# Sums of squares for the post-mix and post-FFN RMS norms accumulated tile by tile during the output projection and the last down projection

A Trainium2 kernel in raw Bass, reviewed for correctness before it was run.

## The reference

~~~python
import jax, jax.numpy as jnp
from jax import lax
import numpy as np
D_MODEL = 2048
BATCH = 1
SEQ = 256
DEPTH = 1
DEC_BATCH = 8
DEC_SEQ = 8
PAST_LEN = 2048
PAGE_SIZE = 128
MIX_WIDTH = D_MODEL // 2
RWKV_HEAD_DIM = 64
RWKV_HEADS = MIX_WIDTH // RWKV_HEAD_DIM
DECAY_RANK = 64
AAA_RANK = 64
GATE_RANK = 128
SGU_CHUNK = 128
SGU_GROUPS = 8
SGU_GROUP_DIM = MIX_WIDTH // SGU_GROUPS
XATTN_HEADS = 4
XATTN_HEAD_DIM = MIX_WIDTH // XATTN_HEADS
MEM_LEN = 256
N_BRANCH = 3
D_FF = 11 * D_MODEL // 4
CONV_WIDTH = 3
RMS_EPS = 1e-6
LN_EPS = 1e-5
GN_EPS = 64e-5
N_SHIFT = 3 * MIX_WIDTH + DECAY_RANK + AAA_RANK + GATE_RANK
N_IN = N_SHIFT + 2 * MIX_WIDTH + MIX_WIDTH + N_BRANCH * D_MODEL
kernel_name = 'rwkv7_sgu_memxattn_gated_hybrid_step'
def rmsnorm(x, g):
    xf = x.astype(jnp.float32)
    y = xf * lax.rsqrt(jnp.mean(xf * xf, axis=-1, keepdims=True) + RMS_EPS)
    return (y * g.astype(jnp.float32)).astype(x.dtype)
def rwkv7_mix(rw, wkv0, w0, w_decay, a0, w_aaa, w_gate, k_k, k_a, r_k, lnx_w, lnx_b):
    f32 = jnp.float32
    B, T, _ = rw.shape
    W = MIX_WIDTH
    r, k, v, xw, xa, xg = jnp.split(rw.astype(f32), [W, 2 * W, 3 * W, 3 * W + DECAY_RANK, 3 * W + DECAY_RANK + AAA_RANK], axis=-1)
    w_log = -jax.nn.softplus(-(w0.astype(f32) + jnp.tanh(xw) @ w_decay.astype(f32))) - 0.5
    decay = jnp.exp(-jnp.exp(w_log))
    a = jax.nn.sigmoid(a0.astype(f32) + xa @ w_aaa.astype(f32))
    g = jax.nn.sigmoid(xg) @ w_gate.astype(f32)
    kk = k * k_k.astype(f32)
    k = k * (1.0 + (a - 1.0) * k_a.astype(f32))
    heads = lambda t: t.reshape(B, T, RWKV_HEADS, RWKV_HEAD_DIM)
    kk = heads(kk)
    kk = kk / jnp.maximum(jnp.sqrt(jnp.sum(kk * kk, axis=-1, keepdims=True)), 1e-12)
    r_h, k_h, v_h, w_h, a_h = heads(r), heads(k), heads(v), heads(decay), heads(a)
    a_vec = -kk
    b_vec = kk * a_h
    def step(S, inp):
        r_t, w_t, k_t, v_t, av_t, bv_t = inp
        sa = jnp.einsum('bhvk,bhk->bhv', S, av_t)
        S = S * w_t[:, :, None, :] + sa[..., None] * bv_t[:, :, None, :] + v_t[..., None] * k_t[:, :, None, :]
        return S, jnp.einsum('bhvk,bhk->bhv', S, r_t)
    seq = tuple(jnp.moveaxis(t, 1, 0) for t in (r_h, w_h, k_h, v_h, a_vec, b_vec))
    S, ys = lax.scan(step, wkv0.astype(f32), seq)
    y = jnp.moveaxis(ys, 0, 1)
    mu = jnp.mean(y, axis=-1, keepdims=True)
    var = jnp.mean(jnp.square(y - mu), axis=-1, keepdims=True)
    yn = ((y - mu) * lax.rsqrt(var + GN_EPS)).reshape(B, T, W) * lnx_w.astype(f32) + lnx_b.astype(f32)
    bonus = jnp.sum(r_h * k_h * r_k.astype(f32), axis=-1, keepdims=True) * v_h
    out = (yn + bonus.reshape(B, T, W)) * g
    return out.astype(rw.dtype), S.astype(wkv0.dtype)
def sgu_mix(gu, gv, sgu_g, sgu_b, w_s, b_s):
    B, T, W = gv.shape
    u = jax.nn.gelu(gu)
    vf = jax.nn.gelu(gv).astype(jnp.float32)
    mu = jnp.mean(vf, axis=-1, keepdims=True)
    var = jnp.mean(jnp.square(vf - mu), axis=-1, keepdims=True)
    v = (((vf - mu) * lax.rsqrt(var + LN_EPS)) * sgu_g.astype(jnp.float32) + sgu_b.astype(jnp.float32)).astype(gv.dtype)
    n_chunks = -(-T // SGU_CHUNK)
    pad = n_chunks * SGU_CHUNK - T
    vp = jnp.pad(v, ((0, 0), (0, pad), (0, 0))).reshape(B, n_chunks, SGU_CHUNK, SGU_GROUPS, SGU_GROUP_DIM)
    tril = jnp.tril(jnp.ones((SGU_CHUNK, SGU_CHUNK), dtype=bool))
    ws = jnp.where(tril, w_s, jnp.zeros_like(w_s))
    s = jnp.einsum('gts,bnsgc->bntgc', ws, vp) + jnp.transpose(b_s)[None, None, :, :, None]
    s = s.reshape(B, n_chunks * SGU_CHUNK, W)[:, :T]
    return u * s, v
def memory_kv(mem, g_mem, w_mem_k, w_mem_v):
    B, M, _ = mem.shape
    mn = rmsnorm(mem, g_mem)
    k = (mn @ w_mem_k).reshape(B, M, XATTN_HEADS, XATTN_HEAD_DIM)
    v = (mn @ w_mem_v).reshape(B, M, XATTN_HEADS, XATTN_HEAD_DIM)
    return k, v
def mem_xattn(q, mem_k, mem_v):
    B, T, _ = q.shape
    qh = q.reshape(B, T, XATTN_HEADS, XATTN_HEAD_DIM)
    s = jnp.einsum('bthd,bmhd->bhtm', qh, mem_k).astype(jnp.float32) * (XATTN_HEAD_DIM ** -0.5)
    pr = jax.nn.softmax(s, axis=-1).astype(q.dtype)
    return jnp.einsum('bhtm,bmhd->bthd', pr, mem_v).reshape(B, T, MIX_WIDTH)
def conv_ffn(h, conv_prev, w_up, conv_w, conv_b, w_down):
    T = h.shape[1]
    up = h @ w_up
    ext = jnp.concatenate([conv_prev.astype(up.dtype), up], axis=1)
    conv = conv_b + sum(conv_w[j] * ext[:, j:j + T] for j in range(CONV_WIDTH))
    gate, val = jnp.split(conv, 2, axis=-1)
    out = (jax.nn.gelu(gate) * val) @ w_down
    return out, ext[:, -(CONV_WIDTH - 1):]
def layer(x, shift_prev, wkv0, mem_k, mem_v, conv_prev, p):
    B, T, _ = x.shape
    xn = rmsnorm(x, p['g_pre_mix'])
    proj = xn @ p['w_in']
    W = MIX_WIDTH
    rw, gu, gv, q, gt = jnp.split(proj, [N_SHIFT, N_SHIFT + W, N_SHIFT + 2 * W, N_SHIFT + 3 * W], axis=-1)
    prev = jnp.concatenate([shift_prev[:, None, :].astype(rw.dtype), rw[:, :-1]], axis=1)
    rw_s = rw + p['mu_shift'] * (prev - rw)
    a_out, wkv_new = rwkv7_mix(rw_s, wkv0, p['w0'], p['w_decay'], p['a0'], p['w_aaa'], p['w_gate'],
                               p['k_k'], p['k_a'], p['r_k'], p['lnx_w'], p['lnx_b'])
    b_out, v_rows = sgu_mix(gu, gv, p['sgu_g'], p['sgu_b'], p['w_s'], p['b_s'])
    c_out = mem_xattn(q, mem_k, mem_v)
    branches = jnp.stack([a_out, b_out, c_out], axis=2)
    br = jnp.einsum('btnw,nwd->btnd', branches, p['w_branch'])
    gates = jax.nn.sigmoid(gt.reshape(B, T, N_BRANCH, D_MODEL))
    mix = jnp.sum(gates * br, axis=2) @ p['w_out']
    h = x + rmsnorm(mix, p['g_post_mix'])
    f, conv_new = conv_ffn(rmsnorm(h, p['g_pre_ffn']), conv_prev, p['w_up'], p['conv_w'], p['conv_b'], p['w_down'])
    y = h + rmsnorm(f, p['g_post_ffn'])
    return y, rw[:, -1], wkv_new, v_rows, conv_new
def setup_inputs(seed: int = 0) -> dict:
    key = jax.random.key(seed)
    ks = iter(jax.random.split(key, 48))
    f32 = jnp.float32
    L, D, W, F2 = DEPTH, D_MODEL, MIX_WIDTH, 2 * D_FF
    nrm = lambda shape, s: jax.random.normal(next(ks), shape, f32) * s
    gain = lambda shape: 1.0 + nrm(shape, 0.05)
    return {
        'x_prompt': nrm((BATCH, SEQ, D), 1.0),
        'x_sample': nrm((DEC_BATCH, DEC_SEQ, D), 1.0),
        'mem_prompt': nrm((BATCH, MEM_LEN, D), 1.0),
        'state_wkv': nrm((L, DEC_BATCH, RWKV_HEADS, RWKV_HEAD_DIM, RWKV_HEAD_DIM), 0.3),
        'state_shift': nrm((L, DEC_BATCH, N_SHIFT), 1.0),
        'cache_mem_k': nrm((L, DEC_BATCH, MEM_LEN, XATTN_HEADS, XATTN_HEAD_DIM), 1.0),
        'cache_mem_v': nrm((L, DEC_BATCH, MEM_LEN, XATTN_HEADS, XATTN_HEAD_DIM), 1.0),
        'state_ffn_conv': nrm((L, DEC_BATCH, CONV_WIDTH - 1, F2), 1.0),
        'g_pre_mix': gain((L, D)),
        'w_in': nrm((L, D, N_IN), D ** -0.5),
        'mu_shift': jax.random.uniform(next(ks), (L, N_SHIFT), f32),
        'w0': jax.random.uniform(next(ks), (L, W), f32, -5.0, -0.5),
        'w_decay': nrm((L, DECAY_RANK, W), DECAY_RANK ** -0.5),
        'a0': nrm((L, W), 0.5),
        'w_aaa': nrm((L, AAA_RANK, W), AAA_RANK ** -0.5),
        'w_gate': nrm((L, GATE_RANK, W), GATE_RANK ** -0.5),
        'k_k': 0.85 + nrm((L, W), 0.05),
        'k_a': gain((L, W)),
        'r_k': nrm((L, RWKV_HEADS, RWKV_HEAD_DIM), 0.1),
        'lnx_w': gain((L, W)),
        'lnx_b': nrm((L, W), 0.02),
        'sgu_g': gain((L, W)),
        'sgu_b': nrm((L, W), 0.02),
        'w_s': nrm((L, SGU_GROUPS, SGU_CHUNK, SGU_CHUNK), SGU_CHUNK ** -0.5),
        'b_s': 1.0 + nrm((L, SGU_GROUPS, SGU_CHUNK), 0.1),
        'g_mem': gain((L, D)),
        'w_mem_k': nrm((L, D, W), D ** -0.5),
        'w_mem_v': nrm((L, D, W), D ** -0.5),
        'w_branch': nrm((L, N_BRANCH, W, D), W ** -0.5),
        'w_out': nrm((L, D, D), D ** -0.5),
        'g_post_mix': gain((L, D)),
        'g_pre_ffn': gain((L, D)),
        'w_up': nrm((L, D, F2), D ** -0.5),
        'conv_w': nrm((L, CONV_WIDTH, F2), CONV_WIDTH ** -0.5),
        'conv_b': nrm((L, F2), 0.02),
        'w_down': nrm((L, D_FF, D), D_FF ** -0.5),
        'g_post_ffn': gain((L, D)),
    }
def reference(x_prompt, x_sample, mem_prompt, state_wkv, state_shift, cache_mem_k, cache_mem_v, state_ffn_conv,
              g_pre_mix, w_in, mu_shift, w0, w_decay, a0, w_aaa, w_gate, k_k, k_a, r_k, lnx_w, lnx_b,
              sgu_g, sgu_b, w_s, b_s, g_mem, w_mem_k, w_mem_v, w_branch, w_out, g_post_mix, g_pre_ffn,
              w_up, conv_w, conv_b, w_down, g_post_ffn):
    y_p, y_s = x_prompt, x_sample
    B = x_prompt.shape[0]
    wkv_p_l, sh_p_l, mk_p_l, mv_p_l, cv_p_l = [], [], [], [], []
    wkv_s_l, sh_s_l, vr_s_l, cv_s_l = [], [], [], []
    for l in range(DEPTH):
        p = dict(g_pre_mix=g_pre_mix[l], w_in=w_in[l], mu_shift=mu_shift[l], w0=w0[l], w_decay=w_decay[l],
                 a0=a0[l], w_aaa=w_aaa[l], w_gate=w_gate[l], k_k=k_k[l], k_a=k_a[l], r_k=r_k[l],
                 lnx_w=lnx_w[l], lnx_b=lnx_b[l], sgu_g=sgu_g[l], sgu_b=sgu_b[l], w_s=w_s[l], b_s=b_s[l],
                 w_branch=w_branch[l], w_out=w_out[l], g_post_mix=g_post_mix[l], g_pre_ffn=g_pre_ffn[l],
                 w_up=w_up[l], conv_w=conv_w[l], conv_b=conv_b[l], w_down=w_down[l], g_post_ffn=g_post_ffn[l])
        mk_p, mv_p = memory_kv(mem_prompt, g_mem[l], w_mem_k[l], w_mem_v[l])
        shift0 = jnp.zeros((B, N_SHIFT), x_prompt.dtype)
        wkv0 = jnp.zeros((B, RWKV_HEADS, RWKV_HEAD_DIM, RWKV_HEAD_DIM), x_prompt.dtype)
        conv0 = jnp.zeros((B, CONV_WIDTH - 1, 2 * D_FF), x_prompt.dtype)
        y_p, sh_p, wkv_p, _, cv_p = layer(y_p, shift0, wkv0, mk_p, mv_p, conv0, p)
        y_s, sh_s, wkv_s, vr_s, cv_s = layer(y_s, state_shift[l], state_wkv[l], cache_mem_k[l], cache_mem_v[l],
                                             state_ffn_conv[l], p)
        wkv_p_l.append(wkv_p); sh_p_l.append(sh_p); mk_p_l.append(mk_p); mv_p_l.append(mv_p); cv_p_l.append(cv_p)
        wkv_s_l.append(wkv_s); sh_s_l.append(sh_s); vr_s_l.append(vr_s); cv_s_l.append(cv_s)
    new_wkv_prompt = jnp.stack(wkv_p_l)
    new_shift_prompt = jnp.stack(sh_p_l)
    new_mem_k_prompt = jnp.stack(mk_p_l)
    new_mem_v_prompt = jnp.stack(mv_p_l)
    new_ffn_conv_prompt = jnp.stack(cv_p_l)
    new_wkv_sample = jnp.stack(wkv_s_l)
    new_shift_sample = jnp.stack(sh_s_l)
    new_sgu_v_sample = jnp.stack(vr_s_l)
    new_ffn_conv_sample = jnp.stack(cv_s_l)
    return (y_p, y_s, new_wkv_prompt, new_shift_prompt, new_mem_k_prompt, new_mem_v_prompt, new_ffn_conv_prompt,
            new_wkv_sample, new_shift_sample, new_sgu_v_sample, new_ffn_conv_sample)
_drawn_inputs = setup_inputs
def setup_inputs(seed=0):
    import zlib
    import numpy as np
    out = dict(_drawn_inputs(seed))
    spreads = {}
    factors = {'lnx_b': 6.371, 'sgu_b': 2.835, 'conv_b': 3.433}
    for name, (base, spread) in spreads.items():
        noise = np.random.default_rng([zlib.crc32(name.encode()), seed]).standard_normal(out[name].shape)
        drawn = base * np.exp(spread * noise) if base else spread * noise
        out[name] = __import__('jax').numpy.asarray(drawn.astype(out[name].dtype))
    for name, factor in factors.items():
        out[name] = (out[name] * factor).astype(out[name].dtype)
    return out
~~~

## The kernel before

This version passed the check below.

Parts that the change does not touch are left out, as marked.

~~~python
from contextlib import ExitStack, contextmanager
import concourse.bass as bass
from concourse import mybir
F32 = mybir.dt.float32
F32R = mybir.dt.float32r
ALU = mybir.AluOpType
ACT = mybir.ActivationFunctionType
AX_X = mybir.AxisListType.X
ds = bass.ds
P = 128
D = 2048
KD = D // P
TP, NB, TB = 256, 8, 8
TS = NB * TB
T = TP + TS
W = D // 2
KW = W // P
HD = 64
NH = W // HD
NSH = 3 * W + 64 + 64 + 128
KSH = NSH // P
CH = 64
NCK = TP // CH
NC = NCK + 1
XT_ = T + 24
MEM = 256
XH = 4
DFF = 11 * D // 4
F2 = 2 * DFF
KF = DFF // P
NCH = KF // 4
EXT = TP + 1 + NB * (TB + 1)
CEXT = TP + 2 + NB * (TB + 2)
RMS_EPS, LN_EPS, GN_EPS = 1e-6, 1e-5, 64e-5
C_DECAY = 0.6065306597126334
NS = 2
U_MEM, U_RW, U_GUQ = 0, 16, 42
U_BR = [66, 90, 114]
U_OUT, U_FFN, U_END = 138, 154, 286
T_MEM, T_RW, T_GUQ = 0, 8, 34
T_BR = [58, 90, 122]
T_OUT, T_FFN = 154, 170
PARTS_FFN = 2 * U_FFN
PARAMS = [("g_pre_mix", D), ("mu_shift", NSH), ("w0", W), ("a0", W), ("k_k", W), ("k_a", W), ("r_k", W),
          ("lnx_w", W), ("lnx_b", W), ("sgu_g", W), ("sgu_b", W), ("g_mem", D), ("g_post_mix", D),
          ("g_pre_ffn", D), ("g_post_ffn", D), ("conv_w", 3 * F2), ("conv_b", F2)]
COL = {}
# ... lines 48 to 51 left out
NPRM = _at
# ... lines 53 to 78 left out
def hybrid_step(nc, A, O):
    ctx = ExitStack()
    with ctx:
        sems = {}
        def S(name):
            if name not in sems:
                sems[name] = ctx.enter_context(nc.semaphore(name))
            return sems[name]
        def sb(name, shape, dt=F32):
            return ctx.enter_context(nc.sbuf_tensor(name, shape, dt))
# ... lines 89 to 113 left out
        bank = [ctx.enter_context(nc.psum_tensor(f"bank{i}", [P, 512], F32)) for i in range(8)]
# ... lines 115 to 127 left out
        def parts_of(u):
# ... lines 129 to 137 left out
            return base + (2 * (j + 1) if j < 4 else 8 + 4 * (j - 3) if j < 8 else 24 + 2 * (j - 7))
        def lin(c, k, i):
            return c if not k else k * i + c
        def load_unit(sp, src, c, k=0, i=0):
            if c >= 2 or k:
                count = lin(c - 1, k, i)
# ... lines 144 to 150 left out
        def pe_left(eng, c, k, i, parts_k):
            if c >= NS or k:
                eng.wait_ge(S("parts"), lin(parts_of(c - NS), parts_k, i))
        def hi_unit(act, c, k=0, i=0, pk=None):
            if c >= U_END:
                return
            act.wait_ge(S(f"raw_loaded{c % 2}"), lin(16 * (c // 2 + 1), 8 * k, i))
            pe_left(act, c, k, i, 2 * k if pk is None else pk)
            act.activation(hi[c % NS][:, :], raw[c % 2][:, :], ACT.Copy).then_inc(S("hi_done"), 1)
        def lo_unit(dve, c, k=0, i=0, pk=None):
            if c >= U_END:
                return
            dve.wait_ge(S("hi_done"), lin(c + 1, k, i))
            pe_left(dve, c, k, i, 2 * k if pk is None else pk)
            dve.tensor_tensor(lo[c % NS][:, :], raw[c % 2][:, :], hi[c % NS][:, :], ALU.subtract)\
               .then_inc(S("lo_done"), 1)
        def bank_free(pe, t, k=0, i=0):
            if t >= 4:
                pe.wait_ge(S(f"tile_out{t % 4}"), lin(t // 4, k // 4, i))
        def three(pe, out, a_hi, a_lo, b_hi, b_lo, first, last):
            pe.matmul(out, a_hi, b_hi, start=first, stop=False)
            pe.matmul(out, a_hi, b_lo, start=False, stop=False)
            return pe.matmul(out, a_lo, b_hi, start=False, stop=last)
        def pe_group_steps(pe, u, t, xh, xl, units, uk=0, tk=0, i=0, chunks=None):
            for h in range(units):
                pe.wait_ge(S("lo_done"), lin(u + h + 1, uk, i))
                s = (u + h) % NS
                for c in range(2):
# ... lines 179 to 193 left out
        def tile_ready(eng, u, pk=0, i=0, part=2):
            eng.wait_ge(S("parts"), lin(parts_of(u) if part == 2 else parts_of(u) - 2 + part, pk, i))
        def kv(w, k0, n0, nk=8, nn=256):
            return w.rearrange("(kt p) n -> p kt n", p=P)[:, k0:k0 + nk, ds(n0, nn) if not isinstance(n0, int) else slice(n0, n0 + nn)]
# ... lines 198 to 251 left out
        def sp_parameters_and_x(sp):
            row = 0
            for name, n in PARAMS:
                src = A[name].rearrange("(r p) -> r p", p=P)
                k, at = n // P, 0
                while at < k:
                    m = min(k - at, P - row % P)
                    c = 128 * (row // P)
                    sp.dma_start(wk[row % P:row % P + m, c:c + 128], src[at:at + m, :]).then_inc(S("par_in"), 16)
                    at += m
                    row += m
            shift = A["state_shift"].rearrange("b (j p) -> (b j) p", p=P)
            sp.dma_start(wk[:, 640:768], shift[0:P, :]).then_inc(S("par_in"), 16)
            sp.dma_start(wk[0:80, 768:896], shift[P:208, :]).then_inc(S("par_in"), 16)
            for k in range(2):
                sp.dma_start(x_tok[k], A["x_prompt"][128 * k:128 * k + 128, :]).then_inc(S("x_in"), 16)
# ... lines 268 to 315 left out
        def entry_pe(pe):
# ... lines 317 to 323 left out
            pe.transpose(bank[5][:, 128:256], wk[:, 640:768], ident[:, :])
            pe.transpose(bank[5][:, 256:336], wk[0:80, 768:896], ident[0:80, 0:80]).then_inc(S("entry_ps"), 1)
            pe.wait_ge(S("tok_normed"), 2)
            for k in range(8):
# ... lines 328 to 363 left out
        def mem_act(act, aa):
            for u in range(16):
# ... lines 366 to 372 left out
                if u % 4 == 3:
                    for t in range(2 * (u // 4), 2 * (u // 4) + 2):
# ... lines 375 to 377 left out
                        if t >= 4:
                            act.wait_ge(S(f"mem_stored{t % 4}"), 16)
                        act.activation(mkv_stage[t % 4], bank[t % 4][:, :], ACT.Copy).then_inc(S(f"tile_out{t % 4}"), 1)
                if u == 3:
                    act.wait_ge(S("ms_ready"), 2)
# ... lines 383 to 403 left out
        def mem_pool(pool):
            for t in range(8):
                pool.wait_ge(S(f"tile_out{t % 4}"), t // 4 + 1)
                g, tt = t // 2, t % 2
                dst = O["mem_k"] if g < 2 else O["mem_v"]
                pool.dma_start(dst[128 * tt:128 * tt + 128, 512 * (g % 2):512 * (g % 2) + 512], mkv_stage[t % 4])\
                    .then_inc(S(f"mem_stored{t % 4}"), 16)
        def split_x_act(act, aa):
            act.wait_ge(S("x_g"), KD)
            tile_ready(act, 15)
            for c in range(4):
# ... lines 415 to 434 left out
        def rw_out(act, k, t, tk=0, i=0):
# ... lines 436 to 438 left out
            act.activation(rw[:, kk, TP + 1:EXT].rearrange("p k (b t) -> p (k b) t", b=NB)[:, :, 1:1 + TB],
                           bank[b][:, TP:T].rearrange("p (b t) -> p b t", b=NB), ACT.Copy).then_inc(S(f"tile_out{b}"), 1)
        def rw_act(act):
            def group(u, t, k, uk=0, i=0):
# ... lines 443 to 479 left out
        RING = (4, 5, 7)
        PR = {}
# ... lines 482 to 487 left out
        NPR = len(PR)
        OUT = {}
# ... lines 490 to 492 left out
        N_OUT = len(OUT)
# ... lines 494 to 496 left out
        def shift_pool(pool):
            pool.wait_ge(S("shift_stage"), 2)
            pool.dma_start(O["shift_p"], sh_stage[0:KSH, 0:128]).then_inc(S("state_stored"), 16)
            pool.dma_start(O["shift_s"][0:102, :], sh_stage[KSH:128, 0:128]).then_inc(S("state_stored"), 16)
            pool.dma_start(O["shift_s"][102:208, :], sh_stage[0:106, 128:256]).then_inc(S("state_stored"), 16)
        shift_d = zz[:, 640:640 + EXT - 1]
        def wkv_pool(pool):
# ... lines 504 to 516 left out
            for j in range(KW):
# ... lines 518 to 520 left out
                for h in range(2):
                    src = s_out.rearrange("v (b h k) -> v b h k", b=NB, h=2)[:, :, h, :]
                    pool.dma_start(O["wkv_s"][:, 2 * j + h].rearrange("b v k -> v b k"), src).then_inc(S("state_stored"), 16)
                pool.dma_start(O["wkv_p"][2 * j:2 * j + 2].rearrange("h v k -> v h k"),
                               sp_out.rearrange("v (h k) -> v h k", h=2)).then_inc(S("state_stored"), 16)
                if j + 1 < KW:
                    pool.wait_ge(S("wkv_ps"), PS0 + NPR * (j + 1))
# ... lines 528 to 545 left out
        def shift_dve(dve, vv):
            for t in range(4):
                dve.wait_ge(S(f"tile_out{t}"), 8 if t >= 2 else 9)
            vv.do(dve.tensor_copy(last_t[:, 0:KSH], rw[:, :, TP]))
            vv.do(dve.tensor_copy(last_t[:, KSH:].rearrange("p (b k) -> p k b", b=NB), smp(rw, KSH)[:, :, :, TB]), "last_rows")
# ... lines 551 to 598 left out
        STEPS = dict(enumerate([0]+[1]*46+[0]*3)); STEPS.update({PR['S4']: 2, PR['tr0']: 2})
        assert sum(STEPS.values()) == 48, sum(STEPS.values())
        UNIT_END = [next(p for p in range(NPR) if sum(STEPS.get(x, 0) for x in range(p + 1)) >= 8 * (j + 1)) for j in range(6)]
        def wkv_dve(dve, vv, n):
            u = U_BR[n]
            with vv.loop(4 * n, 4 * n + 4, PER_V) as i:
# ... lines 605 to 689 left out
                prepare_al(dve, vv, i + 1)
                dve.wait_ge(S("state_stored"), 48 * (i + 1))
                for m in range(2):
                    ps(f"tr{m}", False)
# ... lines 694 to 715 left out
        PER_V = {"dve": 26, "kk_sq": 1, "logs": 1, "ring_out": N_OUT, "rk_ready": 1, "ops_ready": 1, "r_ready": 1,
# ... lines 717 to 784 left out
        def wkv_pe(pe, n):
            u, t = U_BR[n], T_BR[n]
            with pe.Fori(4 * n, 4 * n + 4) as i:
# ... lines 788 to 802 left out
                def begin(name, *needs):
# ... lines 804 to 810 left out
                    if p >= 3 and name != "g":
# ... lines 812 to 814 left out
                        else:
                            wait("low_out", 2 * i + 3 + (before == "za"))
                    if need:
                        wait("ring_out", OUT0 + N_OUT * i + 1 + max(need))
# ... lines 819 to 936 left out
        def guq_act(act):
            act.wait_ge(S("state_stored"), 48)
            for n, dst in enumerate((gu, gv, q)):
                with act.Fori(2 * n, 2 * n + 2) as i:
                    for g in range(2):
                        for h in range(2):
                            hi_unit(act, U_GUQ + 2 * g + 2 + h, 4, i)
                        for c in range(2):
# ... lines 945 to 947 left out
                            act.activation(o, bank[t % 4][:, 0:T], ACT.Copy if n == 2 else ACT.Gelu_apprx_tanh)\
                                .then_inc(S(f"tile_out{t % 4}"), 1)
        def guq_dve(dve, vv):
            dve.wait_ge(S("shift_stage"), 2)
            dve.wait_ge(S("state_stored"), 48)
            vv.do(dve.memset(q[:, :, T:XT_], 0.0), "q_pad")
            for k in (24, 25):
# ... lines 955 to 966 left out
        def sgu_pool(pool):
# ... lines 968 to 972 left out
            for n, src in enumerate((bh, bl)):
                pool.dma_start(A["sgu_parts"][n], src[:, :, :].rearrange("p k t -> p (k t)")).then_inc(S("sgu_away"), 16)
        def sgu_dve(dve, vv):
            for t in range(4):
                dve.wait_ge(S(f"tile_out{t}"), 14 if t >= 2 else 15)
            gvt = gv.rearrange("p k t -> p t k")
            vv.do(dve.tensor_reduce(v_mu, gvt, AX_X, ALU.add), "v_sum")
# ... lines 980 to 1022 left out
        def sgu_pe(pe):
# ... lines 1024 to 1029 left out
            for f in range(6):
                pe.wait_ge(S("v_normed"), KW)
                if f >= 4:
                    pe.wait_ge(S("vt_out"), f - 3)
# ... lines 1034 to 1064 left out
        XSCALE = float(W // XH) ** -0.5
        FILLS = 8
        def at_base(b):
            return 4 + FILLS * b
        def attn_pool(pool):
            def load(b, dst, cache, mem, sem):
                src = A[cache][b].rearrange("(m p) h d -> p m (h d)", p=P) if b < NB else O[mem].rearrange("(m p) c -> p m c", p=P)
                pool.dma_start(dst, src).then_inc(S(sem), 16)
            def keys(b):
                if b == 1:
# ... lines 1075 to 1217 left out
        def attn_split_dve(dve, vv):
            dve.wait_ge(S("bh_ready"), 2)
            dve.wait_ge(S("sgu_away"), 32)
            vv.do(dve.tensor_tensor(bl[:, :, :], q[:, :, 0:T], bh[:, :, :], ALU.subtract), "bl_ready")
            vv.do(dve.memset(mixf, 0.0))
        def branch_act_unit(act, j, i):
            hi_unit(act, U_BR[0] + j + 2, 6, i)
            if j % 3 == 1:
                for c in range(2):
                    t = T_BR[0] + 4 * (j // 3) + c
                    tile_ready(act, U_BR[0] + j, 12, i, c + 1)
                    act.wait_ge(S("gate_free"), 4 * i + 2 * (j // 3) + c + 1)
                    act.activation(gs[:, c, :], bank[t % 4][:, 0:T], ACT.Tanh, scale=0.5).then_inc(S(f"tile_out{t % 4}"), 1)
        def add_branch(dve, vv, n, g, c, i):
            tg = T_BR[0] + 4 * g + c
            tb = tg + 2
            dve.wait_ge(S(f"tile_out{tg % 4}"), 2 * i + tg // 4 + 1)
            tile_ready(dve, U_BR[0] + 3 * g + 2, 12, i, c + 1)
            gate = gs[:, c, :]
            dve.scalar_tensor_tensor(out=gate, in0=gate, scalar=1.0, in1=bank[tb % 4][:, 0:T],
                                     op0=ALU.add, op1=ALU.mult).then_inc(S(f"tile_out{tb % 4}"), 1)
            dve.wait_ge(S(f"tile_out{tb % 4}"), 2 * i + tb // 4 + 1)
            m = mix[:, ds(4 * i - 16 * n + 2 * g + c, 1), :].rearrange("p k t -> p (k t)")
            vv.do(dve.tensor_tensor(m, m, gate, ALU.add), "gate_free")
        def branch_pe(pe):
            with pe.Fori(8, 12) as i:
                for g in range(2):
                    pe_group(pe, U_BR[0] + 3 * g, T_BR[0] + 4 * g, ah, al_, 2, 6, 8, i)
                    pe.wait_ge(S("bl_ready"), 3)
                    pe_group(pe, U_BR[0] + 3 * g + 2, T_BR[0] + 4 * g + 2, bh, bl, 1, 6, 8, i)
        def branch_act(act, aa):
            tile_ready(act, U_BR[2] - 1)
            act.wait_ge(S("gated_out"), KW + 1)
            aa.do(act.activation(bh[:, :, :], rw[:, 0:KW, 0:T], ACT.Copy), "bh_ready")
            with act.Fori(8, 12) as i:
                for j in range(6):
                    branch_act_unit(act, j, i)
        def branch_dve(dve, vv):
            dve.wait_ge(S("bh_ready"), 3)
            vv.do(dve.tensor_tensor(bl[:, :, :], rw[:, 0:KW, 0:T], bh[:, :, :], ALU.subtract), "bl_ready")
            with vv.loop(8, 12, {"gate_free": 4}) as i:
                for g in range(2):
                    for h in range(3):
                        lo_unit(dve, U_BR[0] + 3 * g + 2 + h, 6, i)
                    for c in range(2):
                        add_branch(dve, vv, 2, g, c, i)
        mo = wk[:, 0:5120].rearrange("p (k t) -> p k t", k=KD)
        def out_pe(pe):
            with pe.Fori(0, 4) as i:
                for g in range(2):
                    pe_group(pe, U_OUT + 2 * g, T_OUT + 2 * g, ah, al_, 2, 4, 4, i, None if g else "mx_lo")
        def out_act(act, aa):
            tile_ready(act, U_OUT - 2)
            for c in range(4):
                act.wait_ge(S("gate_free"), 38 + 4 * c)
                aa.do(act.activation(ah[:, 4 * c:4 * c + 4, :], mix[:, 4 * c:4 * c + 4, :], ACT.Copy, scale=0.5), "mx_hi")
            with act.Fori(0, 4) as i:
                for g in range(2):
                    for h in range(2):
                        hi_unit(act, U_OUT + 2 * g + 2 + h, 4, i)
                    for c in range(2):
                        t = T_OUT + 2 * g + c
                        tile_ready(act, U_OUT + 2 * g + 1, 8, i, c + 1)
                        act.activation(mo[:, ds(4 * i + 2 * g + c, 1), :].rearrange("p k t -> p (k t)"),
                                       bank[t % 4][:, 0:T], ACT.Copy).then_inc(S(f"tile_out{t % 4}"), 1)
        def out_dve(dve, vv):
            for c in range(4):
                dve.wait_ge(S("mx_hi"), c + 1)
                vv.do(dve.scalar_tensor_tensor(out=al_[:, 4 * c:4 * c + 4, :], in0=mix[:, 4 * c:4 * c + 4, :], scalar=0.5,
                                               in1=ah[:, 4 * c:4 * c + 4, :], op0=ALU.mult, op1=ALU.subtract), "mx_lo")
            with dve.Fori(0, 4) as i:
                for h in range(4):
                    lo_unit(dve, U_OUT + 2 + h, 4, i)
        red, rstd = gs[:, 0, :], gs[:, 1, :]
        red_more = zz[:, 640:960]
        def rms_squares_act(act, aa, src, sq, ready=None):
            for c in range(4):
                if ready:
                    act.wait_ge(S(ready), 4 * (c + 1))
                aa.do(act.activation(sq[:, 1280 * c:1280 * c + 1280], src[:, 1280 * c:1280 * c + 1280], ACT.Square), "rms_squares")
        def rms_root_act(act, aa, n):
            act.wait_ge(S("rms_mean"), n + 1)
            aa.do(act.activation(rstd, rstd, ACT.Sqrt), "rms_root")
        def rms_dve(dve, vv, n, sq):
            for c in range(4):
                dve.wait_ge(S("rms_squares"), 4 * n + c + 1)
                vv.do(dve.tensor_reduce(red_more if c else red, sq[:, 1280 * c:1280 * c + 1280].rearrange("p (k t) -> p t k", k=4),
                                        AX_X, ALU.add), None)
                if c:
                    vv.do(dve.tensor_tensor(red, red, red_more, ALU.add), "rms_sum" if c == 3 else None)
            dve.wait_ge(S("rms_ps"), n + 1)
            vv.do(dve.tensor_scalar(rstd, bank[4][:, 0:T], 1.0 / D, RMS_EPS, ALU.mult, ALU.add), "rms_mean")
            dve.wait_ge(S("rms_root"), n + 1)
            vv.do(dve.reciprocal(rstd, rstd), "rms_ready_t")
        def rms_pe(pe, n):
            pe.wait_ge(S("rms_sum"), n + 1)
            pe.matmul(bank[4][:, 0:T], ones[:, :], red, start=True, stop=True).then_inc(S("rms_ps"), 1)
        x2_tok = [rwr[:, 0:D], rwr[:, D:2 * D], rwr[0:TS, 2 * D:3 * D]]
        cst_raw = qr[:, 0:11 * P]
        cst = rwr[:, 5552:5552 + 16 * 88].rearrange("p (r k) -> p r k", r=16)
        tail = rwr[:, 6960:6960 + 18 * 88].rearrange("p (r k) -> p r k", r=18)
        def res_pool(pool, pp):
            pool.wait_ge(S("bl_ready"), 3)
            for k in range(2):
                pool.dma_start(x2_tok[k], A["x_prompt"][128 * k:128 * k + 128, :]).then_inc(S("x2_in"), 16)
            pool.dma_start(x2_tok[2], A["x_sample"]).then_inc(S("x2_in"), 16)
            pool.dma_start(cst_raw.rearrange("p (j n) -> p j n", n=P),
                           A["state_ffn_conv"].rearrange("b r (k c) -> (b r k) c", c=P).rearrange("(j p) c -> p j c", p=P))\
                .then_inc(S("x2_in"), 16)
            pool.wait_ge(S("res_ps"), KD)
            pp.do(pool.memset(ext[:, :, 0:2], 0.0))
            pp.do(pool.memset(rwr[:, 1352:4056], 0.0), "ext_set")
            pool.wait_ge(S("hn_lo"), 4)
            pp.do(pool.memset(wk[:, 0:5120], 0.0), "sum_zero")
        def res_act(act, aa):
            for t in range(4):
                act.wait_ge(S(f"tile_out{t}"), T_FFN // 4 + (1 if t < T_FFN % 4 else 0))
            act.wait_ge(S("mx_lo"), 4)
            rms_squares_act(act, aa, wk[:, 0:5120], mixf)
            rms_root_act(act, aa, 0)
            rms_squares_act(act, aa, mixf, wk[:, 0:5120], "h_ready")
            rms_root_act(act, aa, 1)
            for c in range(4):
                act.wait_ge(S("hn"), 4 * (c + 1))
                aa.do(act.activation(ah[:, 4 * c:4 * c + 4, :], mo[:, 4 * c:4 * c + 4, :], ACT.Copy), "hn_hi")
            for f in range(3):
                act.wait_ge(S("cst_ps"), f + 1)
                w = 512 if f < 2 else 384
                aa.do(act.activation(rwr[:, 5552 + 512 * f:5552 + 512 * f + w], bank[4 + f][:, 0:w], ACT.Copy), "cst_out")
        def res_dve(dve, vv):
            dve.wait_ge(S("state_stored"), 48 * (KW + 1))
            rms_dve(dve, vv, 0, mixf)
            for k in range(KD):
                vv.do(dve.scalar_tensor_tensor(out=mo[:, k, :], in0=mo[:, k, :], scalar=pcol("g_post_mix", k), in1=rstd,
                                               op0=ALU.mult, op1=ALU.mult))
                dve.wait_ge(S("res_ps"), k + 1)
                vv.do(dve.tensor_tensor(mix[:, k, :], mo[:, k, :], bank[4 + k % 4][:, 0:T], ALU.add), "h_ready")
            rms_dve(dve, vv, 1, wk[:, 0:5120])
            def lo_parts(c):
                dve.wait_ge(S("hn_hi"), c + 1)
                vv.do(dve.tensor_tensor(al_[:, 4 * c:4 * c + 4, :], mo[:, 4 * c:4 * c + 4, :], ah[:, 4 * c:4 * c + 4, :],
                                        ALU.subtract), "hn_lo")
            for c in range(4):
                for k in range(4 * c, 4 * c + 4):
                    vv.do(dve.scalar_tensor_tensor(out=mo[:, k, :], in0=mix[:, k, :], scalar=pcol("g_pre_ffn", k), in1=rstd,
                                                   op0=ALU.mult, op1=ALU.mult), "hn")
                if c:
                    lo_parts(c - 1)
            lo_parts(3)
        def res_pe(pe):
            rms_pe(pe, 0)
            pe.wait_ge(S("x2_in"), 64)
            for k in range(KD):
                if k >= 4:
                    pe.wait_ge(S("h_ready"), k - 3)
                else:
                    pe.wait_ge(S("rms_ready_t"), 1)
                x_transposes(pe, x2_tok, k, bank[4 + k % 4]).then_inc(S("res_ps"), 1)
            pe.wait_ge(S("h_ready"), KD)
            rms_pe(pe, 1)
            pe.wait_ge(S("rms_ready_t"), 2)
            for f in range(3):
                for j in range(4 * f, min(4 * f + 4, 11)):
                    last = pe.transpose(bank[4 + f][:, 128 * (j % 4):128 * (j % 4) + 128], cst_raw[:, 128 * j:128 * j + 128], ident[:, :])
                last.then_inc(S("cst_ps"), 1)
        ext = rwr[:, 0:1352].rearrange("p (k t) -> p k t", k=4)
        cgate = rwr[:, 1352:2704].rearrange("p (k t) -> p k t", k=4)
        cval = rwr[:, 2704:4056].rearrange("p (k t) -> p k t", k=4)
        facc = mo
        UF, TF = U_FFN, T_FFN
        def smp_c(t):
# ... lines 1389 to 1392 left out
        def down_pe(pe, u, t, k=0, i=0, c=0):
            pe.wait_ge(S("ff_lo"), lin(c, 2 if k else 0, i))
            for g in range(4):
                pe.wait_ge(S("lo_done"), lin(u + g + 1, 12 if k else 0, i))
                s = (u + g) % NS
                for c4 in range(4):
# ... lines 1399 to 1405 left out
        def ffn_pe(pe):
            up_pe(pe, UF, TF, 0, 0, "hn_lo")
            up_pe(pe, UF + 4, TF + 4)
            with pe.Fori(0, NCH - 1) as i:
                up_pe(pe, UF + 8, TF + 8, 1, i)
                down_pe(pe, UF + 12, TF + 12, 1, i, 2)
                up_pe(pe, UF + 16, TF + 28, 1, i)
            down_pe(pe, U_END - 4, T_FFN + 8 + 24 * (NCH - 1), 0, 0, 2 * NCH)
        def ffn_act(act, aa):
            def rows(u, t, q, g, k=0, i=0):
                tk, pk = (24, 32) if k else (0, 0)
                for c in range(2):
                    l, b = 2 * g + c, (t + c) % 4
                    if q >= 4:
                        act.wait_ge(S("ext_free"), lin(q + c - 3, 8 if k else 0, i))
                    tile_ready(act, u, pk, i, c + 1)
                    act.activation(ext[:, l, 2:2 + TP], bank[b][:, 0:TP], ACT.Copy)
                    act.activation(smp_c(ext)[:, l, :, 2:2 + TB], bank[b][:, TP:T].rearrange("p (b t) -> p b t", b=NB),
                                   ACT.Copy).then_inc(S(f"tile_out{b}"), 1)
            def his(u, n, k=0, i=0):
                for h in range(n):
                    hi_unit(act, u + h + 2, 12 if k else 0, i, 32 if k else 0)
            def gate():
                act.wait_ge(S("gate_conv"), aa.value("gate_act") + 1)
                aa.do(act.activation(rwr[:, 1352:2704], rwr[:, 1352:2704], ACT.Gelu_apprx_tanh), "gate_act")
            def split(turn):
                act.wait_ge(S("ff"), turn + 1)
                aa.do(act.activation(bh[:, 0:4, 0:TP], cval[:, :, 0:TP], ACT.Copy), "ff_hi")
                aa.do(act.activation(bh[:, 0:4, TP:T].rearrange("p k (b t) -> p k b t", b=NB), smp_c(cval)[:, :, :, 0:TB], ACT.Copy),
                      "ff_hi")
            act.wait_ge(S("ext_set"), 1)
            for half in range(2):
                u, t = UF + 4 * half, TF + 4 * half
                his(u, 2)
                rows(u + 1, t, 4 * half, 0)
                his(u + 2, 2)
                rows(u + 3, t + 2, 4 * half + 2, 1)
                if half == 0:
                    gate()
            with aa.loop(0, NCH - 1, {"gate_act": 1, "ff_hi": 2}) as i:
                his(UF + 8, 2, 1, i)
                rows(UF + 9, TF + 8, 8, 0, 1, i)
                his(UF + 10, 1, 1, i)
                split(i)
                his(UF + 11, 1, 1, i)
                rows(UF + 11, TF + 10, 10, 1, 1, i)
                his(UF + 12, 6, 1, i)
                gate()
                rows(UF + 17, TF + 28, 12, 0, 1, i)
                his(UF + 18, 2, 1, i)
                rows(UF + 19, TF + 30, 14, 1, 1, i)
            split(NCH - 1)
            for g in range(2):
                hi_unit(act, U_END - 2 + g)
        def ffn_dve(dve, vv):
            def conv(t, q, k=0, i=0):
                l, half = q % 4, q // 4 % 2
                dst = cval if half else cgate
                dve.wait_ge(S(f"tile_out{t % 4}"), lin(t // 4 + 1, 6 if k else 0, i))
                tile = KF * half + 4 * (q // 8) + l
                def col(c):
                    return ds(4 * i + c, 1) if k else slice(c, c + 1)
                vv.do(dve.tensor_copy(smp_c(ext)[:, l, :, 0:2],
                                      cst.rearrange("p (b r) k -> p b r k", r=2)[:, :, :, col(tile)].rearrange("p b r k -> p b (r k)")))
                for j in range(3):
                    w = prm[:, col(COL["conv_w"] + 88 * j + tile)]
                    o, x = dst[:, l, 0:336], ext[:, l, j:j + 336]
                    if j == 0:
                        vv.do(dve.tensor_scalar(o, x, w, prm[:, col(COL["conv_b"] + tile)], ALU.mult, ALU.add))
                    else:
                        vv.do(dve.scalar_tensor_tensor(out=o, in0=x, scalar=w, in1=o, op0=ALU.mult, op1=ALU.add),
                              "gate_conv" if j == 2 and q % 8 == 3 else None)
                vv.do(dve.tensor_copy(tail[:, 0:2, col(tile)].rearrange("p r k -> p (r k)"), ext[:, l, TP:TP + 2]))
                vv.do(dve.tensor_copy(tail[:, 2:18, :].rearrange("p (b r) k -> p b r k", r=2)[:, :, :, col(tile)]
                                      .rearrange("p b r k -> p b (r k)"), smp_c(ext)[:, l, :, TB:TB + 2]), "ext_free")
            def value(turn):
                dve.wait_ge(S("gate_act"), turn + 1)
                vv.do(dve.tensor_tensor(rwr[:, 2704:4056], rwr[:, 2704:4056], rwr[:, 1352:2704], ALU.mult), "ff")
            def split(turn):
                dve.wait_ge(S("ff_hi"), 2 * turn + 2)
# ... lines 1486 to 1488 left out
            def lo(u, k=0, i=0):
                lo_unit(dve, u + 2, 12 if k else 0, i, 32 if k else 0)
            def down(u, t, g, k=0, i=0):
                for c in range(4):
                    tt = t + 4 * g + c
                    b = tt % 4
                    dve.wait_ge(S("parts"), lin(parts_of(u + g) - 3 + c, 32 if k else 0, i))
                    f = facc[:, 4 * g + c, :]
                    dve.tensor_tensor(f, f, bank[b][:, 0:T], ALU.add).then_inc(S(f"tile_out{b}"), 1)
                    dve.wait_ge(S(f"tile_out{b}"), lin(tt // 4 + 1, 6 if k else 0, i))
            for u in range(8):
                lo(UF + u)
# ... lines 1501 to 1505 left out
            dve.wait_ge(S("sum_zero"), 1)
            with vv.loop(0, NCH - 1, PER_F) as i:
                lo(UF + 8, 1, i)
                conv(TF + 6, 6, 1, i)
                lo(UF + 9, 1, i)
                conv(TF + 7, 7, 1, i)
                value(i)
                lo(UF + 10, 1, i)
                split(i)
                conv(TF + 8, 8, 1, i)
                lo(UF + 11, 1, i)
                for g in range(4):
                    down(UF + 12, TF + 12, g, 1, i)
                    lo(UF + 12 + g, 1, i)
                lo(UF + 16, 1, i)
                conv(TF + 9, 9, 1, i)
                conv(TF + 10, 10, 1, i)
                lo(UF + 17, 1, i)
                conv(TF + 11, 11, 1, i)
                lo(UF + 18, 1, i)
                conv(TF + 28, 12, 1, i)
                lo(UF + 19, 1, i)
                conv(TF + 29, 13, 1, i)
            for q in (6, 7):
                conv(TF + q + 24 * (NCH - 1), 8 * (NCH - 1) + q)
            value(NCH - 1)
            split(NCH - 1)
            for g in range(4):
                down(U_END - 4, T_FFN + 8 + 24 * (NCH - 1), g)
                lo(U_END - 4 + g)
        PER_F = {"dve": 39, "gate_conv": 1, "ext_free": 8, "ff": 1, "ff_lo": 2}
        y_stage = [rwr[:, 0:D], rwr[:, D:2 * D], rwr[0:TS, 2 * D:3 * D]]
        tail_stage = raw[0]
        def end_act(act, aa):
            for t in range(4):
                act.wait_ge(S(f"tile_out{t}"), 434 // 4 + (1 if t < 434 % 4 else 0))
            rms_squares_act(act, aa, wk[:, 0:5120], rwr[:, 0:5120])
            rms_root_act(act, aa, 2)
            for f in range(4):
                act.wait_ge(S("tail_ps"), f + 1)
                w = 512 if f < 3 else 128
                aa.do(act.activation(tail_stage[:, 512 * f:512 * f + w], bank[4 + f][:, 0:w], ACT.Copy), "tail_out")
            for f in range(12):
                c, k = f // 3, f % 3
                act.wait_ge(S("y_ps"), KW + f + 1)
                m = TS if k == 2 else P
                aa.do(act.activation(y_stage[k][:, 512 * c:512 * c + 512], bank[4 + f % 4][0:m, :], ACT.Copy), "y_staged")
        def end_dve(dve, vv):
            rms_dve(dve, vv, 2, rwr[:, 0:5120])
            for k in range(KD):
                vv.do(dve.scalar_tensor_tensor(out=facc[:, k, :], in0=facc[:, k, :], scalar=pcol("g_post_ffn", k), in1=rstd,
                                               op0=ALU.mult, op1=ALU.mult))
                vv.do(dve.tensor_tensor(facc[:, k, :], facc[:, k, :], mix[:, k, :], ALU.add), "y_ready")
        def end_pe(pe):
            rms_pe(pe, 2)
            pe.wait_ge(S("rms_ready_t"), 3)
            tails = rwr[:, 6960:6960 + 18 * 88]
            pieces = [(0, 128), (128, 48)] + [(176 + 128 * j, 128) for j in range(11)]
            pe.wait_ge(S("ext_free"), 8 * NCH)
            for n, (at, m) in enumerate(pieces):
                last = pe.transpose(bank[4 + n // 4][0:m, 128 * (n % 4):128 * (n % 4) + 128], tails[:, at:at + m], ident[:, :])
                if n % 4 == 3 or n == len(pieces) - 1:
                    last.then_inc(S("tail_ps"), 1)
            for f in range(12):
                c, k = f // 3, f % 3
                pe.wait_ge(S("y_ready"), 4 * c + 4)
                if f < 4:
                    pe.wait_ge(S("tail_out"), f + 1)
                else:
                    pe.wait_ge(S("y_staged"), f - 3)
                m = TS if k == 2 else P
                for j in range(4):
                    last = pe.transpose(bank[4 + f % 4][0:m, 128 * j:128 * j + 128], facc[:, 4 * c + j, 128 * k:128 * k + m], ident[:, :])
                last.then_inc(S("y_ps"), 1)
        def end_pool(pool):
# ... lines 1581 to 1589 left out
            pool.wait_ge(S("sguv_stored"), 16)
            pool.wait_ge(S("state_stored"), 48 * (KW + 1))
            for t in range(4):
                pool.wait_ge(S(f"mem_stored{t}"), 32)
# ... lines 1594 to 1605 left out
        def _(sp):
# ... lines 1607 to 1624 left out
            with sp.Fori(0, 4) as i:
                for g in range(2):
                    for h in range(2):
                        load_unit(sp, kv(A["w_out"], 8 * h, 512 * i + 256 * g), U_OUT + 2 * g + h, 4, i)
            def up(half, c, k, i):
                for g in range(2):
                    for h in range(2):
                        n0 = half * DFF + 256 * g + (512 if k else 0)
                        load_unit(sp, kv(A["w_up"], 8 * h, lin(n0, 512 if k else 0, i)), c + 2 * g + h, 12 if k else 0, i)
            def down(rows, c, k, i):
                src = A["w_down"].rearrange("(c kt p) n -> p c kt n", kt=4, p=P)
                for g in range(4):
                    cc = ds(i, 1) if k else slice(rows, rows + 1)
                    load_unit(sp, src[:, cc, :, 512 * g:512 * g + 512].rearrange("p c kt n -> p (c kt) n"), c + g, 12 if k else 0, i)
            up(0, UF, 0, 0)
            up(1, UF + 4, 0, 0)
# ... lines 1641 to 1707 left out
_INS = {'x_prompt': (TP, D), 'x_sample': (TS, D), 'mem_prompt': (MEM, D), 'state_wkv': (NB, NH, HD, HD), 'state_shift': (NB, NSH),
# ... lines 1709 to 1714 left out
_OUTS = [("y_p", (TP, D), (1, TP, D)), ("y_s", (TS, D), (NB, TB, D)),
# ... lines 1716 to 1720 left out
def kernel(**inputs):
# ... lines 1722 to 1727 left out
    for name, shape in _INS.items():
        a = _np.ascontiguousarray(_np.asarray(inputs[name])).reshape(shape)
        arrays[f"in_{name}"] = a
        ins[name] = nc.dram_tensor(f"in_{name}", a.shape, _mybir.dt.from_np(a.dtype), kind="ExternalInput").ap()
    for name, shape, _ in _OUTS:
        outs[name] = nc.dram_tensor(f"out_{name}", shape, _mybir.dt.float32, kind="ExternalOutput").ap()
    ins["sgu_parts"] = nc.dram_tensor("sgu_parts", (2, P, KW * T), F32R, kind="Internal").ap()
# ... lines 1735 to 1738 left out
~~~

## The change

The sums of squares for the first and third RMS norms used to be computed in one block after the projection had ended. ScalarE now squares each finished tile into one of two `gs` slots, and VectorE adds the slot into a running sum `red`, while TensorE works on the following tiles. Two counters, `tile_squares` and `squares_added`, hand the slots over. When the projection ends, the last squares and adds, the cross-partition matmul and the root remain. The middle norm keeps its block form, with `red` and `rstd` moved into `zz` and `red_more` into `gs`.

~~~diff
--- before.py
+++ after.py
@@ -1261,8 +1261,20 @@
                         lo_unit(dve, U_BR[0] + 3 * g + 2 + h, 6, i)
                     for c in range(2):
                         add_branch(dve, vv, 2, g, c, i)
         mo = wk[:, 0:5120].rearrange("p (k t) -> p k t", k=KD)
+        red, rstd = zz[:, 640:960], zz[:, 960:1280]
+        def square_act(act, n, src, k=0, i=0):
+            act.wait_ge(S("squares_added"), lin(n + (3 if n >= KD else 1), k, i))
+            act.activation(gs[:, n % 2, :], src, ACT.Square).then_inc(S("tile_squares"), 1)
+        def add_squares_dve(dve, n, k=0, i=0):
+            dve.wait_ge(S("tile_squares"), lin(n + 1, k, i))
+            dve.wait_ge(S("squares_added"), lin(n + (4 if n >= KD else 2), k, i))
+            dve.tensor_tensor(red, red, gs[:, n % 2, :], ALU.add).then_inc(S("squares_added"), 1)
+        def start_squares_dve(dve, before):
+            for n in range(2):
+                dve.memset(red, 0.0).then_inc(S("squares_added"), 1)
+                dve.wait_ge(S("squares_added"), before + n + 1)
         def out_pe(pe):
             with pe.Fori(0, 4) as i:
                 for g in range(2):
                     pe_group(pe, U_OUT + 2 * g, T_OUT + 2 * g, ah, al_, 2, 4, 4, i, None if g else "mx_lo")
@@ -1277,20 +1289,25 @@
                         hi_unit(act, U_OUT + 2 * g + 2 + h, 4, i)
                     for c in range(2):
                         t = T_OUT + 2 * g + c
                         tile_ready(act, U_OUT + 2 * g + 1, 8, i, c + 1)
+                        square_act(act, 2 * g + c, bank[t % 4][:, 0:T], 4, i)
                         act.activation(mo[:, ds(4 * i + 2 * g + c, 1), :].rearrange("p k t -> p (k t)"),
                                        bank[t % 4][:, 0:T], ACT.Copy).then_inc(S(f"tile_out{t % 4}"), 1)
         def out_dve(dve, vv):
             for c in range(4):
                 dve.wait_ge(S("mx_hi"), c + 1)
                 vv.do(dve.scalar_tensor_tensor(out=al_[:, 4 * c:4 * c + 4, :], in0=mix[:, 4 * c:4 * c + 4, :], scalar=0.5,
                                                in1=ah[:, 4 * c:4 * c + 4, :], op0=ALU.mult, op1=ALU.subtract), "mx_lo")
+            dve.wait_ge(S("state_stored"), 48 * (KW + 1))
+            start_squares_dve(dve, 0)
             with dve.Fori(0, 4) as i:
-                for h in range(4):
-                    lo_unit(dve, U_OUT + 2 + h, 4, i)
-        red, rstd = gs[:, 0, :], gs[:, 1, :]
-        red_more = zz[:, 640:960]
+                for g in range(2):
+                    for h in range(2):
+                        lo_unit(dve, U_OUT + 2 + 2 * g + h, 4, i)
+                    for c in range(2):
+                        add_squares_dve(dve, 2 * g + c, 4, i)
+        red_more = gs[:, 0, :]
         def rms_squares_act(act, aa, src, sq, ready=None):
             for c in range(4):
                 if ready:
                     act.wait_ge(S(ready), 4 * (c + 1))
@@ -1299,19 +1316,24 @@
             act.wait_ge(S("rms_mean"), n + 1)
             aa.do(act.activation(rstd, rstd, ACT.Sqrt), "rms_root")
         def rms_dve(dve, vv, n, sq):
             for c in range(4):
-                dve.wait_ge(S("rms_squares"), 4 * n + c + 1)
+                dve.wait_ge(S("rms_squares"), c + 1)
                 vv.do(dve.tensor_reduce(red_more if c else red, sq[:, 1280 * c:1280 * c + 1280].rearrange("p (k t) -> p t k", k=4),
                                         AX_X, ALU.add), None)
                 if c:
                     vv.do(dve.tensor_tensor(red, red, red_more, ALU.add), "rms_sum" if c == 3 else None)
+            rms_root_dve(dve, vv, n)
+        def rms_root_dve(dve, vv, n):
             dve.wait_ge(S("rms_ps"), n + 1)
             vv.do(dve.tensor_scalar(rstd, bank[4][:, 0:T], 1.0 / D, RMS_EPS, ALU.mult, ALU.add), "rms_mean")
             dve.wait_ge(S("rms_root"), n + 1)
             vv.do(dve.reciprocal(rstd, rstd), "rms_ready_t")
         def rms_pe(pe, n):
-            pe.wait_ge(S("rms_sum"), n + 1)
+            if n == 1:
+                pe.wait_ge(S("rms_sum"), 1)
+            else:
+                pe.wait_ge(S("squares_added"), KD + 2 if n == 0 else 2 * KD + 4)
             pe.matmul(bank[4][:, 0:T], ones[:, :], red, start=True, stop=True).then_inc(S("rms_ps"), 1)
         x2_tok = [rwr[:, 0:D], rwr[:, D:2 * D], rwr[0:TS, 2 * D:3 * D]]
         cst_raw = qr[:, 0:11 * P]
         cst = rwr[:, 5552:5552 + 16 * 88].rearrange("p (r k) -> p r k", r=16)
@@ -1332,9 +1354,8 @@
         def res_act(act, aa):
             for t in range(4):
                 act.wait_ge(S(f"tile_out{t}"), T_FFN // 4 + (1 if t < T_FFN % 4 else 0))
             act.wait_ge(S("mx_lo"), 4)
-            rms_squares_act(act, aa, wk[:, 0:5120], mixf)
             rms_root_act(act, aa, 0)
             rms_squares_act(act, aa, mixf, wk[:, 0:5120], "h_ready")
             rms_root_act(act, aa, 1)
             for c in range(4):
@@ -1344,10 +1365,10 @@
                 act.wait_ge(S("cst_ps"), f + 1)
                 w = 512 if f < 2 else 384
                 aa.do(act.activation(rwr[:, 5552 + 512 * f:5552 + 512 * f + w], bank[4 + f][:, 0:w], ACT.Copy), "cst_out")
         def res_dve(dve, vv):
-            dve.wait_ge(S("state_stored"), 48 * (KW + 1))
-            rms_dve(dve, vv, 0, mixf)
+            dve.wait_ge(S("squares_added"), KD + 2)
+            rms_root_dve(dve, vv, 0)
             for k in range(KD):
                 vv.do(dve.scalar_tensor_tensor(out=mo[:, k, :], in0=mo[:, k, :], scalar=pcol("g_post_mix", k), in1=rstd,
                                                op0=ALU.mult, op1=ALU.mult))
                 dve.wait_ge(S("res_ps"), k + 1)
@@ -1454,10 +1475,14 @@
                 rows(UF + 17, TF + 28, 12, 0, 1, i)
                 his(UF + 18, 2, 1, i)
                 rows(UF + 19, TF + 30, 14, 1, 1, i)
             split(NCH - 1)
-            for g in range(2):
+            for g in range(5):
                 hi_unit(act, U_END - 2 + g)
+                for n in range(4 * g - 4, 4 * g) if g else ():
+                    t = T_FFN + 8 + 24 * (NCH - 1) + n
+                    act.wait_ge(S(f"tile_out{t % 4}"), t // 4 + 1)
+                    square_act(act, KD + n, facc[:, n, :])
         def ffn_dve(dve, vv):
             def conv(t, q, k=0, i=0):
                 l, half = q % 4, q // 4 % 2
                 dst = cval if half else cgate
@@ -1529,18 +1554,23 @@
             for q in (6, 7):
                 conv(TF + q + 24 * (NCH - 1), 8 * (NCH - 1) + q)
             value(NCH - 1)
             split(NCH - 1)
+            start_squares_dve(dve, KD + 2)
             for g in range(4):
                 down(U_END - 4, T_FFN + 8 + 24 * (NCH - 1), g)
                 lo(U_END - 4 + g)
+                if g:
+                    for n in range(4 * g - 4, 4 * g):
+                        add_squares_dve(dve, KD + n)
+            for n in range(12, 16):
+                add_squares_dve(dve, KD + n)
         PER_F = {"dve": 39, "gate_conv": 1, "ext_free": 8, "ff": 1, "ff_lo": 2}
         y_stage = [rwr[:, 0:D], rwr[:, D:2 * D], rwr[0:TS, 2 * D:3 * D]]
         tail_stage = raw[0]
         def end_act(act, aa):
             for t in range(4):
                 act.wait_ge(S(f"tile_out{t}"), 434 // 4 + (1 if t < 434 % 4 else 0))
-            rms_squares_act(act, aa, wk[:, 0:5120], rwr[:, 0:5120])
             rms_root_act(act, aa, 2)
             for f in range(4):
                 act.wait_ge(S("tail_ps"), f + 1)
                 w = 512 if f < 3 else 128
@@ -1550,9 +1580,10 @@
                 act.wait_ge(S("y_ps"), KW + f + 1)
                 m = TS if k == 2 else P
                 aa.do(act.activation(y_stage[k][:, 512 * c:512 * c + 512], bank[4 + f % 4][0:m, :], ACT.Copy), "y_staged")
         def end_dve(dve, vv):
-            rms_dve(dve, vv, 2, rwr[:, 0:5120])
+            dve.wait_ge(S("squares_added"), 2 * KD + 4)
+            rms_root_dve(dve, vv, 2)
             for k in range(KD):
                 vv.do(dve.scalar_tensor_tensor(out=facc[:, k, :], in0=facc[:, k, :], scalar=pcol("g_post_ffn", k), in1=rstd,
                                                op0=ALU.mult, op1=ALU.mult))
                 vv.do(dve.tensor_tensor(facc[:, k, :], facc[:, k, :], mix[:, k, :], ALU.add), "y_ready")
~~~

## The check

The check is the build for the chip, then a run in the instruction-level simulator with its race detector on. The run must end, and the outputs must be finite and agree with the reference within bounds. The ways it can end:

A. it passes
B. a data race: two accesses to the same memory (SBUF, PSUM or DRAM) that nothing orders, a PSUM bank conflict among them
C. a semaphore race: a wait that different increments can meet, or an increment or clear that is not ordered with a wait and can change what the wait sees
D. deadlock or hang: instructions wait on each other for ever, whether the build finds the cycle, the simulator stops, or the run times out
E. NaN or inf turns up in an output or on the way
F. wrong values: finite, but they differ from the reference by more than the check allows
G. a read of memory that was never written or still holds another tile's data, or an access out of bounds
H. the build refuses the kernel: no space, an operand or instruction that the hardware rules do not allow, or a check of the builder such as low-precision accumulation
I. the chip stops the program with an error

## The review, before the run

**Counts, output projection.** `start_squares_dve(dve, 0)` leaves `squares_added` at 2. Add n waits for `tile_squares` n+1 and `squares_added` n+2, then raises it to n+3. Square n waits for n+1, which for n ≥ 2 means add n-2 has ended, so slot `gs[:, n % 2, :]` is free. With `lin(..., 4, i)` the values run on over four trips, and parity holds because 4 is even. The end value is 18, which is `KD + 2`, as `rms_pe(pe, 0)` and `res_dve` wait.

**Counts, FFN.** The two memsets make 19 and 20. Square 16+n waits for 19+n; add waits for 17+n squares and 20+n adds. The end value is 36 = `2 * KD + 4`. Each counter is raised by one engine only.

**First use of `gs`.** `out_act` has already waited for `gate_free` up to 50, all 2+48 increments, so the branch gates are finished. Before the FFN squares, VectorE's last use of `red_more` precedes the memset that makes 19.

**Deadlock, output loop.** ScalarE issues both `hi_unit` calls before the squares, and VectorE issues both `lo_unit` calls before the adds. Square 2 waits for add 0. Add 0 needs square 0 and the two earlier lo units, none of which needs anything later. The moved `state_stored` wait of 432 equals 48 + 8·48; those stores belong to the shift and wkv phases and need nothing from this loop.

**Deadlock, last down projection.** ScalarE does hi units 284 and 285 before any square; g = 2..4 return early. VectorE does lo 284 after tiles 0–3 and lo 285 after tiles 4–7, then adds 0–3. Square 2 may stall for add 0, but both hi units are already out, so no cycle forms.

**`facc` reads.** t = 418+n, and `tile_out{t % 4}` at `t // 4 + 1` is the value `down` itself awaits for that tile. Tile 4g+c maps to `facc[:, 4 * g + c, :]`, so the index agrees. `end_dve` overwrites `facc` only after `squares_added` reaches 36, which covers all squares.

**`mo` reads in `res_dve`.** The block-square wait is gone, and `squares_added` alone does not cover the last Copy into `mo`. It is closed by `rms_root`: ScalarE waits on all four `tile_out` counters before its Sqrt, and VectorE waits for that Sqrt before the reciprocal and the first read of `mo`.

**PSUM.** `square_act` follows `tile_ready` and precedes the Copy on the same engine that increments `tile_out`, so the bank cannot be refilled under it. `rows` already relies on this pattern. Bank 4 is rewritten only after both reader engines have passed their earlier work.

**`red` and `rstd`.** The matmul of norm 0 is followed by the `rms_ps` wait before norm 1 overwrites `red`. `rms_ps` 2 precedes the FFN memsets. The adds wait on one another explicitly, so there is no stale same-engine read.

**Renumbered counters.** `rms_squares` now gets four increments, matching `c + 1`; `rms_sum` gets one. `rms_mean`, `rms_root`, `rms_ps` and `rms_ready_t` still get three each.

**Numerics.** The bank squared equals the value copied to `mo`, with no scale on either. All 320 columns are written and the accumulation is fp32.

**Least trust.** `zz[:, 960:1280]` is new for `rstd`, and the allocation of `zz` is not shown. `shift_d` proves it reaches 968 only. The slice needs 1280 columns, fp32, and no live alias. `red` at 640:960 is now also live during the projection and the last FFN turn. The `state_stored` wait moved in front of the first write suggests that the layout was considered.

Chances: A 0.85, B 0.04, C 0.01, D 0.02, E 0.01, F 0.02, G 0.02, H 0.03, I 0.00.

Forecast: A

## The result

The version passed the check.

## An earlier try

An earlier version of this change deadlocked:

~~~text
DeadlockException: Deadlock detected!
simulate(): machine quiescent with 6 timeline(s) still parked — deadlock:
  core 0 I-11541: parked on SemWait { wait: SyncWait { sync_type: semaphore, id: 142, ant_name: Some("lo_done"), wait_mode: sem_ge_imm, wait_value: Some(286), wait_reg: None }, receive_overhead_ns: 12 }
  core 0 I-11694: parked on SemWait { wait: SyncWait { sync_type: semaphore, id: 97, ant_name: Some("barrier_Pool_Activation_PE_DVE_SP_release"), wait_mode: sem_ge_imm, wait_value: Some(1), wait_reg: None }, receive_overhead_ns: 0 }
  core 0 I-2416: parked on SemWait { wait: SyncWait { sync_type: semaphore, id: 182, ant_name: Some("squares_added"), wait_mode: sem_ge_imm, wait_value: Some(21), wait_reg: None }, receive_overhead_ns: 8 }
  core 0 I-2418: parked on DeviceAcquire { device: Engine { engine: Activation, component: WAIT_STAGE }, role: OTHER, parts: DeviceParts { mask: 65535, mode: 0 } }
  core 0 I-330: parked on SemWait { wait: SyncWait { sync_type: semaphore, id: 133, ant_name: Some("tail_out"), wait_mode: sem_ge_imm, wait_value: Some(4), wait_reg: None }, receive_overhead_ns: 8 }
[cut]
~~~

From that version to this one:

~~~diff
--- before.py
+++ after.py
@@ -1470,22 +1470,21 @@
                 split(i)
                 his(UF + 11, 1, 1, i)
                 rows(UF + 11, TF + 10, 10, 1, 1, i)
                 his(UF + 12, 6, 1, i)
                 gate()
                 rows(UF + 17, TF + 28, 12, 0, 1, i)
                 his(UF + 18, 2, 1, i)
                 rows(UF + 19, TF + 30, 14, 1, 1, i)
             split(NCH - 1)
-            for g in range(4):
+            for g in range(5):
                 hi_unit(act, U_END - 2 + g)
-                for c in range(4):
-                    n = 4 * g + c
+                for n in range(4 * g - 4, 4 * g) if g else ():
                     t = T_FFN + 8 + 24 * (NCH - 1) + n
                     act.wait_ge(S(f"tile_out{t % 4}"), t // 4 + 1)
                     square_act(act, KD + n, facc[:, n, :])
         def ffn_dve(dve, vv):
             def conv(t, q, k=0, i=0):
                 l, half = q % 4, q // 4 % 2
                 dst = cval if half else cgate
                 dve.wait_ge(S(f"tile_out{t % 4}"), lin(t // 4 + 1, 6 if k else 0, i))
                 tile = KF * half + 4 * (q // 8) + l
~~~

## Which parts matter

Each of these was run through the same check:

- the change without its part at lines 1288 to 1303 (from `with dve.Fori(0, 4) as i:`) of the kernel before: deadlocked ("DeadlockException: Deadlock detected! / simulate(): machine quiescent with 8 timeline(s) still parked — deadlock: /   core 0 I-11770: parked on DeviceAcquire { device: Engine { engine: Activation, component: WAIT_STAGE }, role: OTHER, parts: DeviceParts { mask: 65535, mode: 0 } }")

## Why

**Where hi unit 285 stands in the tail of the last down projection.** This is the riskiest place, and the earlier try decides it. `U_END` is 286, so the remaining weight units are 284 and 285. `hi_unit` returns early for any later number.

In the earlier try, ScalarE's order was hi 284, squares 16 to 19, hi 285. VectorE's order was tiles 0–3, lo 284, tiles 4–7, lo 285, and then the adds, starting with add 16.

Square 18 waits for `squares_added` at `n + 3` = 21. The two memsets of `start_squares_dve(dve, KD + 2)` make 19 and 20, so only add 16 gives 21. Add 16 stands after lo 285, and lo 285 waits for `hi_done` at 286. That value comes from hi 285, which stands behind square 18 on ScalarE. Each engine waited for something behind the other's stopped instruction.

The printed report agrees. One wait is on `squares_added` at 21. Another is on `lo_done` at 286, the value that `down_pe` awaits for the last unit. VectorE's own parked wait is not in the printed part, so its place is read from the code.

In the version that passed, `for n in range(4 * g - 4, 4 * g) if g else ():` delays the squares by one group. Hi 284 and hi 285 are both issued before square 16. Hi 285 itself needs TensorE to finish unit 283, and that needs VectorE's adds of tiles 0–3, which stand earlier. The slip was one group of lag.

**Output loop.** Each group issues two `hi_unit` calls before its squares and two `lo_unit` calls before its adds, so the two engines hand over in the same order. The run with the part from `with dve.Fori(0, 4) as i:` left out deadlocked. Without the adds, `squares_added` cannot pass 2, and square 2 (`g` = 1, `c` = 0 of the first trip) waits for 3. The call that makes the two memsets is inserted just before the part's first line; if it went with the part, square 0 already waits in vain for 1. The same part also holds the `rms_squares` renumbering. With the old `4 * n + c + 1`, norm 1 would wait for 5 against only four increments. ScalarE stops before that, so the run does not test the renumbering by itself.

**Slots and sum.** Square n waits until add n−2 has ended, so the two `gs` slots are never overwritten while being read. Each add waits for the previous add's increment before it reads `red` again. The totals are 18 and 36, which are exactly `KD + 2` and `2 * KD + 4`.

**Reads of `mo` and `facc`.** `squares_added` does not cover the last Copy into `mo`. `rms_root` does: `res_act` waits for all four `tile_out` counters before its Sqrt, and VectorE waits for that Sqrt before its first read of `mo`. For `facc`, ScalarE waits for `t // 4 + 1`, which is the value that `down` reaches for the same tile.

**PSUM.** The square reads the bank before the Copy on the same engine, and only the Copy increments `tile_out`, so the bank is not released early.

**New homes in `zz`.** `red` is now written in `out_dve`, and the `state_stored` wait moved ahead of that first write. Leaving the wait in `res_dve` was not run, and the lines that would show what it protects are left out. The pass shows that the ranges used are in bounds and that the detector found no race there.

## On a chip

No run shown was on a chip, so neither the time saved nor the accuracy of the Square and Sqrt tables is settled; the Trainium skill's "ScalarE: Activation LUTs" says activation functions are table approximations and gives Sqrt a loose error budget. On the same-engine sum into `red`, the Trainium skill's "VectorE: DVE Perf Modes" says program order alone does not make a read-after-write safe, and the code places a semaphore wait between the adds.

## The review in hindsight

The forecast was right. The step that decided it was "ScalarE does hi units 284 and 285 before any square", set beside VectorE's order of lo 285 and then the adds. That is exactly the order which the earlier try had wrong, and the review named the stall at square 2 that would have closed the cycle.

The review was also right that `squares_added` does not cover the last Copy into `mo`, and it found the `rms_root` wait that does.

One line is thinner than the rest: "Bank 4 is rewritten only after both reader engines have passed their earlier work" quotes no code. For the third norm the visible code supports it. ScalarE's `cst_out` copies precede its FFN squares, VectorE's reads precede its adds, and `rms_pe(pe, 2)` waits for 36.

The place given least trust, `zz[:, 960:1280]`, rested on an allocation that is left out, and marking it as unproven was fair. The tail order, where the earlier try failed, could be settled from the printed code, and the review settled it.

## What to carry to other kernels

When a two-slot handover is threaded into engine programs that already hand over something else, write both engines' instruction orders side by side and check that no step needed by the other engine stands behind a wait which that engine can only satisfy later. Do this for the tail apart from the loop: here the lag of one group decided between a deadlock and a pass. When a block wait is removed, look for everything else it ordered, such as the last copy into a buffer, and find the wait that now covers it.
